# A change to a kernel

A Trainium2 kernel in raw Bass. Each change is traced through the code before it is run; then its result is given, and at the end why.

## The inputs

From the reference program:

~~~python
D_MODEL = 1024
BATCH = 1
SEQ = 512
DEPTH = 2
DEC_BATCH = 8
DEC_SEQ = 1
PAST_LEN = 2048
PAGE_SIZE = 128
N_MIXERS = 2
N_MLA_LAYERS = (DEPTH + 1) // 2
N_POOL_LAYERS = DEPTH // 2
EPS = 1e-6
N_HEADS = 8
QK_NOPE_DIM = 128
QK_ROPE_DIM = 64
V_HEAD_DIM = 128
Q_LORA_RANK = 384
KV_LORA_RANK = 256
CACHE_ROW = KV_LORA_RANK + QK_ROPE_DIM
ROPE_THETA = 10000.0
ATTN_SCALE = (QK_NOPE_DIM + QK_ROPE_DIM) ** -0.5
Q_BLOCK = 128
POOL_WINDOWS = (2, 4, 8, 16)
POOL_GROUPS = len(POOL_WINDOWS)
POOL_GROUP_DIM = D_MODEL // POOL_GROUPS
POOL_STATE_LEN = max(POOL_WINDOWS) - 1
PEER_HEADS = 8
PEER_N_KEYS = 128
PEER_N_EXPERTS = PEER_N_KEYS * PEER_N_KEYS
PEER_TOPK = 16
PEER_QUERY_DIM = 256
PEER_HALF = PEER_QUERY_DIM // 2
PEER_BLOCK = 128
PAGE_POOL_NUM = 5
PAGE_POOL_DEN = 4
kernel_name = 'hybrid_mla_pool_peer_adaln_step'
~~~

The reference program's inputs, by name, type and shape:

~~~text
x_prompt: float32 [1, 512, 1024]
x_sample: float32 [8, 1, 1024]
c_prompt: float32 [1, 1024]
c_sample: float32 [8, 1024]
cache_mla: float32 [1, 160, 128, 320]
state_pool: float32 [1, 8, 15, 1024]
page_table: int32 [8, 16]
norm_mix: float32 [2, 1024]
norm_ffn: float32 [2, 1024]
w_ada: float32 [2, 1024, 6144]
b_ada: float32 [2, 6144]
w_mla_in: float32 [1, 1024, 704]
g_q_lat: float32 [1, 384]
g_kv_lat: float32 [1, 256]
w_uq: float32 [1, 384, 1536]
w_uk: float32 [1, 256, 8, 128]
w_uv: float32 [1, 256, 8, 128]
g_qn_nope: float32 [1, 128]
g_qn_rope: float32 [1, 64]
g_kn_nope: float32 [1, 128]
g_kn_rope: float32 [1, 64]
w_mla_out: float32 [1, 1024, 1024]
w_pool: float32 [1, 4, 256, 256]
pool_scale: float32 [1, 1024]
w_peer_q: float32 [2, 1024, 2048]
peer_subkeys: float32 [2, 8, 2, 128, 128]
peer_u: float32 [2, 16384, 1024]
peer_v: float32 [2, 16384, 1024]
~~~

## The kernel

This version passes the check below. Parts that the changes do not touch are left out, as marked.

~~~python
from contextlib import ExitStack
import numpy as np
import concourse.bass as bass
from concourse import mybir
F32 = mybir.dt.float32
U32 = mybir.dt.uint32
I32 = mybir.dt.int32
ALU = mybir.AluOpType
ACT = mybir.ActivationFunctionType
AX_X = mybir.AxisListType.X
P = 128
D = 1024
# ... lines 13 to 17 left out
PAST = 2048
PAGE = 128
NPG = PAST // PAGE
DEPTH = 2
EPS = 1e-6
NH = 8
NOPE, ROPE, VD = 128, 64, 128
QH = NOPE + ROPE
QL, KL = 384, 256
QLC, KLC = QL // P, KL // P
ROW = KL + ROPE
ZW = QL + KL + ROPE
# ... lines 30 to 47 left out
UNIT = ADA // 4
UGRP = UNIT // 4
# ... lines 50 to 53 left out
def shape_constants():
    inv = (10000.0 ** (-np.arange(0, ROPE, 2) / ROPE)).astype(np.float32)
# ... lines 56 to 58 left out
    rot = np.zeros((P, NT + 1, 2, ROPE), np.float32)
# ... lines 60 to 79 left out
def decoder_step(nc, T, O):
    ctx = ExitStack()
    with ctx:
        def sb(name, shape, dt=F32):
            return ctx.enter_context(nc.sbuf_tensor(name, shape, dt))
        sems = {}
        def sem(name):
            if name not in sems:
                sems[name] = ctx.enter_context(nc.semaphore(name))
            return sems[name]
        ada_rows = nc.dram_tensor("ada_rows", (DEPTH, NC, ADA), F32, kind="Internal").ap()
        W = 12240
        x_tok = sb("x_tok", [P, NT + 1, D])
        big = sb("big", [P, 16384])
        ring = sb("ring", [P, 8, D])
        mod_mix = sb("mod_mix", [P, 3, D])
        mod_smp = sb("mod_smp", [P, 3, D])
        hT = sb("hT", [P, DC * P])
        hbuf = sb("hbuf", [P, 3, D])
        work = sb("work", [P, W])
        small = sb("small", [P, 2 * P + SROWS + NS + TOPK + HALF])
        tiny = sb("tiny", [P, 64])
        newton = sb("newton", [P, 48])
        ones = sb("ones", [P, P])
        ident = small[:, 0:P]
# ... lines 105 to 121 left out
        w_ukT = region(big, NH * KL, 16384).rearrange("p (h n) -> p h n", h=NH)
# ... lines 123 to 126 left out
        rows = region(work, (NT + 1) * ROW, W).rearrange("p (t n) -> p t n", t=NT + 1)
# ... lines 128 to 135 left out
        rot = sb("rot", [P, 2, ROPE])
        spare = mod_smp[:, :, :].rearrange("p m n -> p (m n)")
# ... lines 138 to 150 left out
        def mod_pieces(u, g):
            at, end, out = u * UNIT + g * UGRP, u * UNIT + (g + 1) * UGRP, []
            while at < end:
                k_ = at // D
                stop = min(end, (k_ + 1) * D)
# ... lines 156 to 159 left out
        rots = spare[:, rot_at:rot_at + NT * 2 * ROPE].rearrange("p (t a b) -> p t a b", t=NT, a=2)
        rot_of = lambda t: rots[:, t] if t < NT else rot[:, :, :]
        z_of = lambda t: z if t < NT else z_s
        h_of = lambda t: hbuf[:, 0, :] if t < NT else hbuf[:, 2, :]
        qs_of = lambda t: qs if t < NT else qs_s
        ks_of = lambda t: ks if t < NT else ks_s
        oT = hbuf[:, 2, :]
# ... lines 167 to 176 stand in the diff
        q_rot = keep[0:ROPE, 128:192]
        qnT_s = keep[:, 192:256]
        s_own = keep[0:1, 192:256]
        pos[0] = 0
        mod_ffn = region(work, 3 * D, W).rearrange("p (m n) -> p m n", m=3)
        h_keep = region(work, D, W)
        gain = h_keep
        diag = region(work, 2 * GRP * HALF, W).rearrange("p (b j n) -> p b j n", b=2, j=GRP)
        chosen = region(work, 2 * 2 * TOPK, W).rearrange("p (a k s) -> p a k s", a=2, k=2)
        work_slot = region(work, 2 * D, W)
        cached_all = region(work, 13 * ROW, W)
# ... lines 188 to 195 stand in the diff
        gate_s = region(work, TOPK // 2, W)
        vals = region(work, 2 * TOPK, W)
        idx = region(work, 2 * TOPK, W).bitcast(U32)
        idxf2 = [region(work, 2 * TOPK, W)]
# ... lines 200 to 211 left out
        kss = region(big, NPG * NH, 16384)
        krn = region(big, NPG * NH, 16384)
        krt = region(big, NPG * NH, 16384)
        sc_s = region(big, (NPG + 1) * NH, 16384).rearrange("p (g h) -> p g h", g=NPG + 1)
        ps_s = region(big, (NPG + 1) * NH, 16384).rearrange("p (g h) -> p g h", g=NPG + 1)
        ctx_s = region(big, KLC * NH * NS, 16384).rearrange("p (c h s) -> p c h s", c=KLC, h=NH)
        oT_s = region(big, NH * NS, 16384)
        pages = region(big, NS * NPG, 16384)[0:1].bitcast(I32)
# ... lines 220 to 246 left out
        hid_rep = mod_smp[:, 0:2, :]
# ... lines 248 to 252 left out
        pb = [ctx.enter_context(nc.psum_tensor(f"bank{i}", [P, 512], F32)) for i in range(8)]
# ... lines 254 to 294 left out
        page_turn, tail = {}, {}
        t_ = 2
        for r_ in range(NS):
            for g_ in range(NPG):
                while t_ in busy or t_ + 1 in busy:
                    t_ += 1
# ... lines 301 to 307 stand in the diff
        rank_turn = {ranks[k][0:2]: k for k in ranks if ranks[k][2] == 3}
        def pages_till(t):
            return sum(1 for k in page_turn if k < t)
        def scores_till(t):
            return sum(1 for q in range(NT) for h in range(PH) if head_turn(q, h) - 3 < t)
# ... lines 313 to 338 left out
        def _(sp):
            w = Turns(sp, "sp")
            def ld(dst, src, name):
                sp.dma_start(dst, src).then_inc(sem(name), 16)
            ld(small[:, :], T["small"], "consts_in")
            ld(hbuf[:, 0, 0:DC * NC].rearrange("p (c n) -> p c n", c=DC), T["cT"].rearrange("(c p) n -> p c n", p=P), "c_in")
            def mods(dst, l, first, who, n, norm, gain_=hT):
                for m, k in ((0, 1), (1, 0), (2, 2)):
                    cols = slice((first + k) * D, (first + k + 1) * D)
# ... lines 348 to 350 left out
            def sample_mods(l, first):
                for m, k in ((0, 1), (1, 0), (2, 2)):
                    ld(mod_smp[0:NS, m, :], ada_rows[l, 0:NS, (first + k) * D:(first + k + 1) * D], "smp_mods_in")
            def ada_slices(a, b):
                for n in range(a, b):
# ... lines 356 to 360 left out
                    if c < DC:
                        ld(ada_slot[n % ADA_SLOTS], T["w_ada"][l, c * P:(c + 1) * P, cols], f"ada_w_in{n % ADA_SLOTS}")
                    else:
                        ld(ada_slot[n % ADA_SLOTS][0:1, :], T["b_ada"][l:l + 1, cols], f"ada_w_in{n % ADA_SLOTS}")
# ... lines 365 to 367 left out
            mix_w = ((w_in, T["w_mla_in"][0]), (w_uq, T["w_uq"][0]), (w_uk, T["w_uk"][0].rearrange("c h d -> c (h d)")),
                     (w_uv, T["w_uv"][0].rearrange("c h d -> c (h d)")))
# ... lines 370 to 372 left out
            ld(x_tok[0:NS, NT, :], T["x_sample"].rearrange("b s d -> (b s) d"), "x_in0")
            ada_slices(ADA_SLOTS, NSLICE + 3)
            ld(x_tok[:, 0, :], T["x_prompt"][0, 0:P, :], "x_in0")
            sp.wait_ge(sem("c_act"), 1)
            ld(ks, T["norm_mix"][0].partition_broadcast(P), "x_in0")
# ... lines 378 to 383 left out
            for a, size in (("g_q_lat", QL), ("g_kv_lat", KL), ("g_kn_rope", ROPE), ("g_qn_nope", NOPE), ("g_qn_rope", ROPE), ("g_kn_nope", NOPE)):
                ld(gain_all[:, o:o + size], T[a][0].partition_broadcast(P), "gains_in")
                o += size
            ld(rot[:, :, :], T["rot"].rearrange("p (t a b) -> p t a b", t=NT + 1, a=2)[:, NT], "rot_in")
            ld(rots, T["rot"].rearrange("p (t a b) -> p t a b", t=NT + 1, a=2)[:, 0:NT], "rot_in")
# ... lines 389 to 393 left out
            for t in range(1, NT):
                ld(x_tok[:, t, :], T["x_prompt"][0, t * P:(t + 1) * P, :], "x_in")
# ... lines 396 to 398 left out
            ld(w_ukT, T["w_ukT"], "w_ukT_in")
            ada_slices(more + 3 * ADA_SLOTS, UNITS * NSLICE)
            for i, t in enumerate(mla_order):
                w.next("row_ready")
                n = tokens(t)
                if t < NT:
                    ld(O["rows_p"][0, 0, t * P:(t + 1) * P, :], rows[:, t, :], "rows_out")
                else:
                    ld(O["rows_s"].rearrange("l b s n -> (l b s) n"), rows[0:NS, NT, :], "rows_out")
                if i == 2:
                    w.next("own_ready")
                    ld(own_dram, tiny[0:NS, 40:48], "own_out")
# ... lines 411 to 413 left out
                    ld(w_out, T["w_mla_out"][0].rearrange("(c p) n -> p c n", p=P), "out_w_in")
                if i == NT:
                    sp.wait_ge(sem("hT_ps"), NT + 1)
                    for m, k in ((0, 1), (1, 0)):
                        ld(mod_first[:, m, :], ada_rows[0, NC - 1, (3 + k) * D:(4 + k) * D].partition_broadcast(P), "first_in")
            def load_head(l, i, h):
                ld(wk[i % 2], T["wk"][l, h], f"wk_in{i % 2}")
            sp.wait_ge(sem("z_ps"), NT + 1)
# ... lines 422 to 432 stand in the diff
            def sample_rows(l, first, norm):
                for m, k in ((0, 1), (1, 0), (2, 2)):
                    ld(mod_row[0:NS, m, :], ada_rows[l, 0:NS, (first + k) * D:(first + k + 1) * D], "smp_mods_in")
                ld(gain_row[0:NS, :], norm.partition_broadcast(NS), "smp_mods_in")
            def turn(t):
# ... lines 438 to 448 left out
                for n in (S0, S1):
                    for h in range(PH):
                        i = NT * PH + (n - S0) * PH + h
                        if t == smp_open[n] + 2 + 3 * h:
                            if h >= 2:
                                sp.wait_ge(sem("smp_sco_ps"), (n - S0) * PH + h - 1)
                            elif n == S0:
                                sp.wait_ge(sem("smp_out_ps"), 5)
                            else:
# ... lines 458 to 466 stand in the diff
                if t == -5:
                    sp.wait_ge(sem("x_mixed"), NT)
                    ld(pages, T["page_table"].rearrange("(a s) g -> a (s g)", a=1), "table_in")
                    mods(mod_ffn, 0, 3, "prompt", P, T["norm_ffn"][0], gain)
                    sp.wait_ge(sem("rows_out"), 16 * (NT + 1))
                    sp.wait_ge(sem("own_out"), 16)
# ... lines 473 to 479 stand in the diff
                    w.next("mods_set")
                    for m, k in ((0, 1), (1, 0)):
                        ld(mod_ffn[:, m, :], ada_rows[1, NC - 1, (3 + k) * D:(4 + k) * D].partition_broadcast(P), "mods_in")
                    ld(gain, T["norm_ffn"][1].partition_broadcast(P), "mods_in")
                if t == 70:
                    w.next("mods_set")
                for n in mix_at:
                    if t == mix_at[n] - 11:
# ... lines 488 to 490 left out
                        ld(hid[n % 4], T["norm_mix"][1].partition_broadcast(P), "mods_in")
                        sp.wait_ge(sem("sco_ps"), n // 2 * PH)
                        pooling_weights()
                    if t == mix_at[n] - 1:
                        sp.wait_ge(sem("choice_set"), n // 2 * 2 * PH)
                        ld(mod_pool[:, 2, :], ada_rows[1, NC - 1, 2 * D:3 * D].partition_broadcast(P), "pool_gain_in")
                        ld(gain_pool, T["pool_scale"][0].partition_broadcast(P), "pool_gain_in")
                    if t == mix_at[n] + 2:
                        w.next("mods_set")
                if t == out_turn - 2:
                    sp.wait_ge(sem("sco_ps"), NT * PH)
                    sp.wait_ge(sem("ctx_ps"), NS)
                    ld(w_uv_late, T["w_uv"][0].rearrange("(c p) h d -> p c (h d)", p=P), "smp_w_in0")
                    ld(mod_row[0:NS, 2, :], ada_rows[0, 0:NS, 2 * D:3 * D], "smp_gate_in")
                for i in range(4):
                    if t == out_turn - 2 + 2 * i:
                        if i:
                            sp.wait_ge(sem("smp_out_ps"), i)
                        ld(w_out_late[i], T["w_mla_out"][0, 2 * i * VD:2 * (i + 1) * VD].rearrange("(h p) n -> p h n", p=P), f"smp_w_in{(i + 1) % 2}")
# ... lines 510 to 512 left out
                if t == mix_at[6] + 4:
                    sp.wait_ge(sem("h_mix"), 4)
                    ld(O["pst_p"][0, 0], hid[3][P - STATE:P, :], "pst_out")
                if t == smp_open[S0] - 2:
                    sp.wait_ge(sem("smp_added"), 1)
                    sample_rows(0, 3, T["norm_ffn"][0])
                if t == opens[6] + 40:
                    sp.wait_ge(sem("smp_sco_ps"), PH)
                    pooling_weights()
                    ld(pool_gain_s[0:NS], T["pool_scale"][0].partition_broadcast(NS), "gain_s_in")
                    ld(state[0:NS * STATE], T["state_pool"].rearrange("l b r d -> (l b r) d"), "state_in")
                if t == opens[7] + 1:
                    sp.wait_ge(sem("x_routed"), 8)
                    sample_rows(1, 0, T["norm_mix"][1])
                if t == opens[7] + 4:
                    sp.wait_ge(sem("h_mix"), 5)
                    ld(O["pst_s"][0, :, STATE - 1, :], hid_s[0:NS, :], "pst_out")
                if t == opens[7] + 9:
                    sp.wait_ge(sem("x_pooled"), NT + 1)
                    sample_rows(1, 3, T["norm_ffn"][1])
                for n in (4, 5, 6, 7):
                    if t == opens[order[order.index(n) + 1]] + 1:
                        sp.wait_ge(sem("x_routed"), order.index(n) + 1)
                        ld(O["y_p"][0, (n - NT) * P:(n - NT + 1) * P, :], x_tok[:, n - NT, :], "y_out")
# ... lines 537 to 539 left out
            ld(O["y_s"].rearrange("b s d -> (b s) d"), x_tok[0:NS, NT, :], "y_out")
# ... lines 541 to 544 left out
        def _(pe):
            w = Turns(pe, "pe")
            mm = pe.matmul
# ... lines 548 to 551 left out
            def ada_slices(count):
                for _ in range(count):
# ... lines 554 to 562 left out
                    for g in range(4):
                        last = mm(ada_bank(u)[g * UROWS:(g + 1) * UROWS, 0:UGRP], cact[:, c, :] if c < DC else ones[0:1, 0:UROWS],
# ... lines 565 to 571 left out
            def spread_mods(u):
                pe.wait_ge(sem("ada_row"), u + 1)
                for j, (u_, g) in enumerate(spread_groups):
# ... lines 575 to 578 left out
                    mm(pb[2 + j % 3 * 2][:, 0:UGRP], ident[:, g * UROWS + NS:g * UROWS + NS + 1].to_broadcast([P, P]),
                       ada_stage[u], start=True, stop=True).then_inc(sem("bc_ps"), 1)
                    if j < SMP_GROUPS:
                        if j >= 3:
                            pe.wait_ge(sem("smp_dve"), j - 2)
                        mm(pb[3 + j % 3 * 2][0:NS, 0:UGRP], ident[:, g * UROWS:g * UROWS + NS],
# ... lines 585 to 590 left out
            def transpose_h(t, hb):
                n = tokens(t)
                w.next("h_ready")
                for c in range(DC):
                    k = c if n == NS else c % 4
                    last = pe.transpose(pb[4 + (c // 4 if n == P else 0)][:, k * n:k * n + n], hb[0:n, c * P:(c + 1) * P],
                                        ident[0:n, 0:n])
                last.then_inc(sem("hT_ps"), 1)
                ada_point()
            def latents(i):
# ... lines 601 to 612 left out
                for half in range(2):
                    if half:
                        ada_point()
                    for c in range(DC):
                        last = mm(pb[4 + half][0:n, 0:ZW // 2], hT[:, c * n:(c + 1) * n], w_in[:, c, half * ZW // 2:(half + 1) * ZW // 2],
                                  start=(c == 0), stop=(c == DC - 1))
                last.then_inc(sem("z_ps"), 1)
            def project(i):
# ... lines 621 to 632 left out
                for c in range(QLC):
                    pe.transpose(zq[:, c * n:(c + 1) * n], z_of(t)[0:n, c * P:(c + 1) * P], ident[0:n, 0:n])
                for c in range(KLC):
                    pe.transpose(zk[:, c * n:(c + 1) * n], rows[0:n, t, c * P:(c + 1) * P], ident[0:n, 0:n])
                pe.transpose(zk[0:ROPE, KLC * n:KLC * n + n], rows[0:n, t, KL:ROW], ident[0:n, 0:n])\
# ... lines 638 to 642 left out
                for b in range(3):
                    for c in range(QLC):
                        mm(pb[(2, 3, 6)[b]][0:n, :], cqT[:, c, 0:n], w_uq[:, c, b * 512:(b + 1) * 512], start=(c == 0), stop=(c == QLC - 1))
                ada_point()
                for b in range(2):
                    for c in range(KLC):
                        last = mm(pb[b][0:n, :], latT[:, c, 0:n], w_uk[:, c, b * 512:(b + 1) * 512], start=(c == 0), stop=(c == KLC - 1))
                last.then_inc(sem("qk_ps"), 1)
                if t < NT:
# ... lines 652 to 655 left out
                    for b, bank in enumerate(value_bank(t)):
                        for c in range(KLC):
                            last = mm(bank[:, :], latT[:, c, :], w_uv[:, c, b * 512:(b + 1) * 512], start=(c == 0), stop=(c == KLC - 1))
                    last.then_inc(sem("value_ps"), 1)
                ada_point()
            def turn_heads(i):
# ... lines 662 to 667 left out
                for h in range(NH):
                    pe.transpose(pb[(4 if i == 1 else 6) + h // 4][:, h % 4 * P:(h % 4 + 1) * P], q3[:, h, 0:NOPE], ident)
                    pe.transpose(pb[h // 4][0:ROPE, h % 4 * P:(h % 4 + 1) * P], q3[:, h, NOPE:QH], ident)
                    last = pe.transpose(pb[2 + h // 4][:, h % 4 * P:(h % 4 + 1) * P], ks[:, h * NOPE:(h + 1) * NOPE], ident)
                last.then_inc(sem("qkT_ps"), 1)
                ada_point()
            def sample_absorb():
# ... lines 675 to 679 left out
                for h in range(NH):
                    pe.transpose(pb[4][:, h * NS:(h + 1) * NS], q3[:, h, 0:NOPE], ident[0:n, 0:n])
                    last = pe.transpose(pb[5][0:ROPE, h * NS:(h + 1) * NS], q3[:, h, NOPE:QH], ident[0:n, 0:n])
# ... lines 683 to 685 left out
                for c in range(KLC):
                    for h in range(NH):
                        last = mm(pb[2][:, (c * NH + h) * NS:(c * NH + h + 1) * NS], w_ukT[:, h, c * P:(c + 1) * P],
# ... lines 689 to 691 left out
            def attend(t):
# ... lines 693 to 698 left out
                def scores(h):
                    bank = score_bank(h)
                    mm(bank[:, 0:keys], qnT[:, h * P:(h + 1) * P], knT[:, h, 0:keys], start=True, stop=False)
                    mm(bank[:, t * P:keys], ident, causal, start=False, stop=False)
                    mm(bank[:, 0:keys], qrT[0:ROPE, h * P:(h + 1) * P], krT[0:ROPE, 0:keys], start=False, stop=True)\
                        .then_inc(sem("s_ps"), 1)
                def probs_T(h):
                    w.next("p_norm")
                    for k in range(t + 1):
                        last = pe.transpose(pb[2 + h % 2 * 4][:, k * P:(k + 1) * P], probs[h % 3][:, k * P:(k + 1) * P], ident)
                    last.then_inc(sem("pT_ps"), 1)
                def head_out(h):
# ... lines 711 to 717 left out
                    for c in range(t + 1):
                        last = mm(pb[4 + h // 4][:, h % 4 * P:(h % 4 + 1) * P], values[c][:, h * VD:(h + 1) * VD],
# ... lines 720 to 728 left out
            def mix_out(t, b):
                if t == 0 and b == 0:
                    w.next("out_w_in", 16)
                for h in range(NH):
                    if h % 4 == 0 and b == 0:
                        pe.wait_ge(sem(f"o_ready{h // 4}"), t + 1)
                    last = mm(pb[4 + b][:, :], oT[:, h * P:(h + 1) * P], w_out[:, h, b * 512:(b + 1) * 512],
# ... lines 736 to 756 left out
            def turn_page(r, g):
                t = page_at[r, g] - 1
                no = r * NPG + g
                if g % PGRP == 0:
                    pe.wait_ge(sem(f"page_in{g // PGRP}"), 16 * PGRP * (r + 1))
# ... lines 762 to 774 stand in the diff
                       start=(c == 0), stop=(c == KLC - 1), skip_group_check=True)
                mm(pb[6][:, at + 8:at + 16], cachedT[0:ROPE, 2 * P:3 * P], q_rot[:, r * NH:(r + 1) * NH],
                   start=True, stop=True, skip_group_check=True)
                project_half(r, g, 0)
            def project_half(r, g, half):
                no = r * NPG + g
                if no:
                    pe.wait_ge(sem(f"k_squares{half}"), no)
                pe.wait_ge(sem("hT2_ready"), hiddens_till(page_at[r, g]))
                for c in range(KLC):
                    last = mm(pb[2 + half][:, :], cachedT[:, c * P:(c + 1) * P], w_uk[:, c, half * 512:(half + 1) * 512],
                              start=(c == 0), stop=(c == KLC - 1))
# ... lines 787 to 793 stand in the diff
            def context(r):
                pe.wait_ge(sem("p_sum"), r + 1)
# ... lines 796 to 806 stand in the diff
            def sample_heads():
                pe.wait_ge(sem("ctx_ready"), NS)
                pe.wait_ge(sem("smp_w_in0"), 16)
                for h in range(NH):
                    for c in range(KLC):
                        last = mm(pb[6][:, h * NS:(h + 1) * NS], w_uv_late[:, c, h * VD:(h + 1) * VD], ctx_s[:, c, h, :],
                                  start=(c == 0), stop=(c == KLC - 1))
                last.then_inc(sem("smp_out_ps"), 1)
            def sample_out(i):
                if i == 0:
                    pe.wait_ge(sem("smp_o_ready"), 1)
                    pe.wait_ge(sem("k_squares1"), NS * NPG)
                pe.wait_ge(sem(f"smp_w_in{(i + 1) % 2}"), 16 * (i // 2 + 1 + i % 2))
                for b in range(2):
                    for h in range(2):
                        last = mm(pb[2 + b][0:NS, :], oT_s[:, (2 * i + h) * NS:(2 * i + h + 1) * NS], w_out_late[i][:, h, b * 512:(b + 1) * 512],
                                  start=(i == 0 and h == 0), stop=(i == 3 and h == 1))
                last.then_inc(sem("smp_out_ps"), 1)
            def pool(n):
# ... lines 826 to 835 left out
                for c in range(DC):
                    ch = slice(c * P, (c + 1) * P)
                    if s:
                        out = pb[2][:, c * NS:(c + 1) * NS]
                        mm(out, state[0:NS * STATE, ch], bd[0:NS * STATE, 3, c // 2, 0:NS], start=True, stop=False)
                        last = mm(out, hb[0:NS, ch], bd[0:NS, 3, c // 2, NS:2 * NS], start=False, stop=True)
                    else:
                        out = pb[2 + c // 4][:, c % 4 * P:(c % 4 + 1) * P]
                        if n > 4:
                            mm(out, (h_keep if n == 6 else hid[(n - 1) % 4])[:, ch], bd[:, 2, c // 2, :], start=True, stop=False)
                        last = mm(out, hb[:, ch], bd[:, min(n - 4, 1), c // 2, :], start=(n == 4), stop=True)
                last.then_inc(sem("dT_ps"), 1)
            def pool_map(n):
# ... lines 849 to 852 left out
                for g in range(4):
                    for a in range(2):
                        c = 2 * g + a
                        last = mm(pb[g // 2][0:m, g % 2 * GD:(g % 2 + 1) * GD], dT[:, c * m:(c + 1) * m], w_pool[:, c, :],
                                  start=(a == 0), stop=(a == 1))
                last.then_inc(sem("map_ps"), 1)
                if n % 2:
                    w.mark(pe.transpose(pb[2][0:1, 0:1], ident[0:1, 0:1], ident[0:1, 0:1]), "mix_w_free")
            def hidden_T(n):
                m = outs_of(n)
                w.next("h_ready")
                if n < S0:
# ... lines 865 to 868 left out
                    for c in range(DC):
                        last = pe.transpose(pb[2 + c // 4][:, c % 4 * P:(c % 4 + 1) * P], hid[n % 4][:, c * P:(c + 1) * P], ident)
                else:
                    for c in range(DC):
                        last = pe.transpose(pb[2][:, c * NS:(c + 1) * NS], hid_s[0:NS, c * P:(c + 1) * P], ident[0:NS, 0:NS])
                last.then_inc(sem("hT2_ps"), 1)
            def queries(q, h, side):
                i = q * PH + h
                if side == 0:
# ... lines 878 to 880 left out
                    elif i:
                        pe.wait_ge(sem("qT_ready"), i)
                for c in range(DC):
                    last = mm(pb[0][:, side * 2 * P:(side + 1) * 2 * P], wk[i % 2][:, c * 2 * NK + side * NK:c * 2 * NK + (side + 1) * NK],
# ... lines 885 to 887 left out
            def key_scores(q, h):
# ... lines 889 to 894 left out
                for a in range(2):
                    for side in range(2):
                        last = mm(pb[1][:, (2 * a + side) * NK:(2 * a + side + 1) * NK], qT[:, side * 2 * P + a * P:side * 2 * P + (a + 1) * P],
                                  wk[i % 2][:, DC * 2 * NK + side * NK:DC * 2 * NK + (side + 1) * NK], start=True, stop=True, skip_group_check=True)
                last.then_inc(sem("sco_ps"), 1)
            def sample_queries(n, h):
# ... lines 901 to 904 left out
                for side in range(2):
                    for c in range(DC):
                        last = mm(pb[0][:, side * NS:(side + 1) * NS], wk[i % 2][:, c * 2 * NK + side * NK:c * 2 * NK + (side + 1) * NK],
                                  hTs[:, c * NS:(c + 1) * NS], start=(c == 0), stop=(c == DC - 1), skip_group_check=True)
                last.then_inc(sem("smp_q_ps"), 1)
            def sample_scores(n, h):
# ... lines 911 to 914 left out
                for side in range(2):
                    last = mm(pb[1 + 2 * side][0:SROWS, 0:NK], q_diag[:, (side * PH + h) * SROWS:(side * PH + h + 1) * SROWS],
                              wk[i % 2][:, DC * 2 * NK + side * NK:DC * 2 * NK + (side + 1) * NK], start=(h == 0), stop=(h == PH - 1))
                last.then_inc(sem("smp_sco_ps"), 1)
            def repeat_hidden(n):
# ... lines 920 to 922 left out
                for half in range(2):
                    for e in range(2):
                        last = mm(pb[2 + half][e * SROWS:(e + 1) * SROWS, :], sel[0:NS, :], hid_s[0:NS, half * 512:(half + 1) * 512],
                                  start=True, stop=True)
                last.then_inc(sem("rep_ps"), 1)
            def spread_hidden(n, g):
                if g:
                    pe.wait_ge(sem("spread_ready"), n + 1)
                elif n:
                    pe.wait_ge(sem("k_squares1"), pages_till(opens[n] - 2))
                for half in range(2):
                    for e in range(2):
                        last = mm(pb[2 + half][e * HALF:(e + 1) * HALF, :], ident[:, g * HALF:(g + 1) * HALF],
                                  hid[n % 4][:, half * 512:(half + 1) * 512], start=True, stop=True)
                last.then_inc(sem("spread_ps"), 1)
            def spread_choice(n, h):
# ... lines 939 to 943 left out
                for g in range(2 if n < S0 else 1):
                    for e in range(2):
                        last = mm(pb[1][e * HALF:(e + 1) * HALF, g * TOPK:(g + 1) * TOPK].rearrange("p (k s) -> p k s", k=2),
                                  ident[0:ranked_rows(n), g * HALF:(g + 1) * HALF], chosen[0:ranked_rows(n), n % 2, :, e * 8:(e + 1) * 8], start=True, stop=True)
                last.then_inc(sem("choice_ps"), 1)
            def background(t):
# ... lines 950 to 976 left out
                for r in range(NS):
                    if t == tail[r] + 1:
                        spread_max(r)
                    if t == tail[r] + 2:
                        spread_max2(r)
                    if t == tail[r] + 4:
                        context(r)
                    if t == tail[r] + 6:
# ... lines 985 to 1007 left out
            def expert_turn(t):
# ... lines 1009 to 1014 left out
                for half in range(2):
                    for j in range(GRP):
                        s = slot[(t * GRP + j) % SLOTS]
                        out = ybank(i)[half][j * HALF:(j + 1) * HALF, :] if n < S0 else ybank(i)[half][0:m, :]
                        last = mm(out, diag[:, t % 2, j, 0:min(m, HALF)], s[:, D + half * 512:D + (half + 1) * 512],
# ... lines 1020 to 1037 left out
        def _(act):
# ... lines 1039 to 1172 left out
            def copy_page(r, g):
                act.wait_ge(sem("page_ps"), r * NPG + g + 1)
                act.activation(cachedT[:, 0:256], pb[7][:, 0:256], ACT.Copy)
                act.activation(cachedT[0:ROPE, 256:384], pb[7][0:ROPE, 256:384], ACT.Copy).then_inc(sem("pageT"), 1)
            def square_page(r, g, half):
                act.wait_ge(sem(f"kk_ps{half}"), r * NPG + g + 1)
# ... lines 1179 to 1183 left out
            def exp_scores(r):
                act.wait_ge(sem("s_shift"), r + 1)
                act.activation(ps_s[:, :, :], sc_s[:, :, :], ACT.Exp).then_inc(sem("ps_ready"), 1)
# ... lines 1187 to 1351 left out
        def _(dve):
# ... lines 1353 to 1406 left out
            def heads_norm(i, part):
# ... lines 1408 to 1429 left out
                elif part == 3:
# ... lines 1431 to 1433 left out
                elif part == 4:
                    d(tt(q3[:, :, NOPE:QH], q3[:, :, NOPE:QH], heads(16, ROPE), ALU.mult))
                    d(tt(q3[:, :, NOPE:QH], q3[:, :, NOPE:QH], over_heads(gqr, ROPE), ALU.mult))
                    m = [sq[0:n, k * 512:(k + 1) * 512].rearrange("p (h d) -> p h d", h=NH) for k in range(2)]
                    for k in range(2):
                        d(tt(m[k], q3[:, :, NOPE:QH], rt[0:n, k, :].unsqueeze(1).to_broadcast([n, NH, ROPE]), ALU.mult))
# ... lines 1440 to 1442 left out
            def own_scores():
# ... lines 1444 to 1447 left out
                d(dve.tensor_reduce(tiny[0:n, 32:40], sq[0:n, 0:D].rearrange("p (h d) -> p h d", h=NH), AX_X, ALU.add))
                d(tt(sq[0:n, 0:512].rearrange("p (h d) -> p h d", h=NH), q3[:, :, NOPE:QH],
                     rows[0:n, NT, KL:ROW].unsqueeze(1).to_broadcast([n, NH, ROPE]), ALU.mult))
                d(dve.tensor_reduce(tiny[0:n, 40:48], sq[0:n, 0:512].rearrange("p (h d) -> p h d", h=NH), AX_X, ALU.add))
                d(tt(tiny[0:n, 40:48], tiny[0:n, 40:48], tiny[0:n, 32:40], ALU.add), "own_ready")
            def rank(n, h, part, between=lambda: None):
# ... lines 1454 to 1497 left out
                elif part == 1:
# ... lines 1499 to 1501 left out
                elif part == 2:
# ... lines 1503 to 1509 left out
                else:
# ... lines 1511 to 1516 left out
                    first = w.given["rank_step"]
# ... lines 1518 to 1520 left out
                    for k in sides:
                        need(first + 1 + k)
                        step(tt(hot[k], hot[k], idxf[0:m, k * TOPK:(k + 1) * TOPK].unsqueeze(1).to_broadcast([m, TOPK, TOPK]), ALU.mult))
                    for k in sides:
                        need(first + 3 + k)
                        step(dve.tensor_reduce(e_side[0:m, k * TOPK:(k + 1) * TOPK], hot[k], AX_X, ALU.add))
                    need(first + 5)
                    e(ts(e_side[0:m, 0:TOPK], e_side[0:m, 0:TOPK], float(NK), float(l * NK * NK), ALU.mult, ALU.add))
                    e_dst, g_dst = chosen[0:m, n % 2, 0, :], chosen[0:m, n % 2, 1, :]
                    need(first + 6)
# ... lines 1531 to 1534 left out
            def attend(t):
                keys = (t + 1) * P
                def row_max(h):
                    w.next("s_ps")
                    b = score_bank(h)
                    d(dve.tensor_reduce(tiny[:, 60:61], b[:, 0:keys], AX_X, ALU.max))
                    d(ts(tiny[:, 56 + h % 2:57 + h % 2], tiny[:, 60:61], -1.0, None, ALU.mult), "s_neg")
# ... lines 1542 to 1546 left out
                for h in range(NH):
                    w.next("p_ready")
                    d(dve.reciprocal(tiny[:, 61:62], tiny[:, 58 + h % 2:59 + h % 2]))
                    d(ts(probs[h % 3][:, 0:keys], probs[h % 3][:, 0:keys], tiny[:, 61:62], None, ALU.mult), "p_norm")
# ... lines 1551 to 1575 left out
            def sample_mod(j):
                u, g = spread_groups[j]
                dve.wait_ge(sem("smp_ps"), j + 1)
                for m, to, at, size in mod_pieces(u, g):
                    if m < 2:
                        last = dve.tensor_copy(mod_smp[0:NS, m, to:to + size], pb[3 + j % 3 * 2][0:NS, at:at + size])
# ... lines 1582 to 1588 left out
            d(stt(mod_smp[0:NS, 0, :], mod_smp[0:NS, 0, :], 1.0, ks[0:NS, :], ALU.add, ALU.mult), "smp_mods_set")
            norm_scale(x_tok[:, NT, :], h_of(NT), mod_smp, NS, 2)
# ... lines 1591 to 1597 left out
            d(stt(sq[:, 0:NOPE], ident, 1.0, gqn, ALU.mult, ALU.mult, accum_out=q_gain))
# ... lines 1599 to 1626 left out
            d(dve.memset(cached_own, 0.0), "smp_clear")
# ... lines 1628 to 1639 left out
            def final_scores(r):
                dve.wait_ge(sem("k_squares1"), r * NPG + NPG)
# ... lines 1642 to 1646 left out
                both = pb[6][:, 0:256].rearrange("p (g a h) -> p g a h", g=NPG, a=2)
                e(tt(sc_s[:, 0:NPG, :], both[:, :, 0, :], krn[:, :].rearrange("p (g h) -> p g h", g=NPG), ALU.mult))
                e(tt(sc_s[:, 0:NPG, :], sc_s[:, 0:NPG, :], both[:, :, 1, :], ALU.add))
                e(ts(sc_s[0:1, NPG, :], s_own[:, r * NH:(r + 1) * NH], 1.0, None, ALU.mult))
                e(dve.tensor_reduce(tiny[:, 8:8 + NH], sc_s[:, :, :].rearrange("p g h -> p h g"), AX_X, ALU.max), "s_max")
# ... lines 1652 to 1658 stand in the diff
                dve.wait_ge(sem("maxb_ps"), r + 1)
                tt(sc_s[:, :, :], sc_s[:, :, :], pb[6][:, P:P + NH].unsqueeze(1).to_broadcast([P, NPG + 1, NH]), ALU.subtract)\
                    .then_inc(sem("s_shift"), 1)
            def sums(r):
                dve.wait_ge(sem("ps_ready"), r + 1)
                dve.tensor_reduce(tiny[:, 24:24 + NH], ps_s[:, :, :].rearrange("p g h -> p h g"), AX_X, ALU.add).then_inc(sem("p_sum"), 1)
            def contexts(r):
                dve.wait_ge(sem("ctx_ps"), r + 1)
                dve.reciprocal(tiny[0:NH, 32:33], pb[6][0:NH, 144:145]).then_inc(sem("smp_tail"), 1)
                dve.wait_ge(sem("smp_tail"), r * 2 + 2)
                for c in range(KLC):
                    last = ts(ctx_n[c][0:NH, :], pb[6][0:NH, 160 + c * P:160 + (c + 1) * P], tiny[0:NH, 32:33], None, ALU.mult)
                last.then_inc(sem("ctx_norm"), 1)
            def keep_context(r):
                dve.wait_ge(sem("ctx_cols"), r + 1)
                ts(ctx_s[:, :, :, r:r + 1].rearrange("p c h s -> p c (h s)"), pb[6][:, 432:432 + 2 * NH].rearrange("p (c h) -> p c h", c=KLC),
                   1.0, None, ALU.mult).then_inc(sem("ctx_ready"), 1)
# ... lines 1676 to 1707 left out
            def background(t):
# ... lines 1709 to 1755 left out
                for r in range(NS):
                    if t == tail[r]:
                        final_scores(r)
                    if t == tail[r] + 1:
                        top(r)
                    if t == tail[r] + 2:
                        shift(r)
                    if t == tail[r] + 3:
                        sums(r)
                    if t == tail[r] + 5:
                        contexts(r)
                    if t == tail[r] + 6:
# ... lines 1768 to 1807 left out
_INS = ["x_prompt", "x_sample", "cache_mla", "state_pool", "page_table", "norm_mix", "norm_ffn", "w_ada", "b_ada", "w_mla_in",
        "g_q_lat", "g_kv_lat", "w_uq", "w_uk", "w_uv", "g_qn_nope", "g_qn_rope", "g_kn_nope", "g_kn_rope", "w_mla_out",
        "w_pool", "pool_scale"]
_OUTS = [("y_p", (1, SEQ, D)), ("y_s", (NS, 1, D)), ("rows_p", (1, 1, SEQ, ROW)), ("rows_s", (1, NS, 1, ROW)),
         ("pst_p", (1, 1, STATE, D)), ("pst_s", (1, NS, STATE, D))]
# ... lines 1813 to 1819 stand in the diff
    heads = np.asarray(inputs["w_peer_q"]).reshape(DEPTH, DC, P, PH, 2 * NK)
    heads = np.transpose(heads, (0, 3, 2, 1, 4)).reshape(DEPTH, PH, P, DC * 2 * NK)
    keys = np.transpose(inputs["peer_subkeys"], (0, 1, 4, 2, 3)).reshape(DEPTH, PH, PEER_HALF, 2 * NK)
    host["wk"] = np.ascontiguousarray(np.concatenate([heads, keys], axis=-1))
    host["uv"] = np.ascontiguousarray(np.concatenate([inputs["peer_u"], inputs["peer_v"]], axis=-1))
    host.update(shape_constants())
    arrays, T, O = {}, {}, {}
    for name, a in host.items():
        arrays["in_" + name] = a
        T[name] = nc.dram_tensor("in_" + name, a.shape, mybir.dt.from_np(a.dtype), kind="ExternalInput").ap()
    for name, shape in _OUTS:
        O[name] = nc.dram_tensor("out_" + name, shape, F32, kind="ExternalOutput").ap()
    decoder_step(nc, T, O)
    r = run_bass_kernel_spmd(nc, [arrays], core_ids=[0])
    return tuple(r.results[0]["out_" + name] for name, _ in _OUTS)
~~~

## The check

Each version is built for the chip and then run in the instruction-level simulator with its race detector on. The run must end, and the outputs must be finite and agree with the reference within bounds. A version can fail by a data race, a semaphore race, a deadlock, NaN or inf, wrong values, a read of memory that it has not written, or a refusal by the build. The simulator fills memory that was never written with NaN and refuses most reads of bytes that still belong to an earlier tile.

## Change 1, to the kernel above

~~~diff
--- before.py
+++ after.py
@@ -167,10 +167,11 @@
         latT_at = NH * SEQ + SEQ + (NT + 1) * ROW
         probs = [hT[:, 0:SEQ], hT[:, SEQ:2 * SEQ], work[:, latT_at:latT_at + SEQ]]
         score_bank = lambda h: pb[(0, 1, 3)[h % 3]]
-        PGRP = 4
+        PGRP, EARLY = 4, 9
         HEAD_PARTS, HEAD_STEP = (3, 3, 0), (2, 2, 1)
         q_gain = tiny[:, 50:51]
         keep = sb("keep", [P, 256])
+        pages_ahead = sb("pages_ahead", [P, 3 * D])
         own_dram = nc.dram_tensor("own_scores", (NS, NH), F32, kind="Internal").ap()
         cact = work[:, W - DC * UROWS - 80:W - 80].rearrange("p (c n) -> p c n", c=DC)
         q_abs = keep[:, 0:128].rearrange("p (c m) -> p c m", c=KLC)
@@ -188,8 +189,10 @@
         cached_own = region(work, KL, W)
         mod_row = cached_all[:, 0:3 * D].rearrange("p (m n) -> p m n", m=3)
         gain_row = cached_all[:, 3 * D:4 * D]
-        cached = [cached_all[:, g * ROW:(g + 1) * ROW] for g in range(13)]
-        cached += [mod_smp[:, 2, g * ROW:(g + 1) * ROW] for g in range(3)]
+        page_slots = [cached_all[:, g * ROW:(g + 1) * ROW] for g in range(13)]
+        page_slots += [mod_smp[:, 2, g * ROW:(g + 1) * ROW] for g in range(3)]
+        page_slots += [pages_ahead[:, g * ROW:(g + 1) * ROW] for g in range(EARLY)]
+        cached = lambda r, g: page_slots[(r * NPG + g) % len(page_slots)]
         expert = [region(work, KK, W).bitcast(U32) for _ in range(NT)]
         gate = [region(work, KK, W) for _ in range(NT)]
         expert_s = region(work, TOPK // 2, W).bitcast(U32)
@@ -301,7 +304,7 @@
                 page_turn[t_] = (r_, g_)
                 t_ += 2
             tail[r_] = t_
-            t_ += 7
+            t_ += 2
         out_turn = max(tail[NS - 1] + 7, head_turn(3, PH - 1) + 1)
         assert out_turn + 10 < smp_open[S0], out_turn
         page_at = {page_turn[k]: k for k in page_turn}
@@ -422,11 +425,12 @@
             ld(gain_first, T["norm_ffn"][0].partition_broadcast(P), "first_in")
             load_head(0, 0, 0)
             sp.wait_ge(sem("first_set"), 1)
-            def load_pages(r):
-                for g in range(NPG):
+            def load_pages(r, first, end):
+                for g in range(first, end):
                     page = sp.value_load(pages[0:1, r * NPG + g:r * NPG + g + 1], min_val=0, max_val=T["cache_mla"].shape[1] - 1)
-                    ld(cached[g], T["cache_mla"][0, bass.ds(page, 1)].rearrange("a p n -> (a p) n"), f"page_in{g // PGRP}")
-                ld(cached_own[0:1, :], O["rows_s"][0, r:r + 1, 0, 0:KL], f"page_in{NPG // PGRP}")
+                    ld(cached(r, g), T["cache_mla"][0, bass.ds(page, 1)].rearrange("a p n -> (a p) n"), f"page_in{g // PGRP}")
+                if end == NPG:
+                    ld(cached_own[0:1, :], O["rows_s"][0, r:r + 1, 0, 0:KL], f"page_in{NPG // PGRP}")
             def pooling_weights():
                 ld(band.rearrange("p (k n) -> p k n", k=16), T["band"].rearrange("p (k n) -> p k n", k=16), "pool_in")
                 ld(w_pool, T["w_pool"][0].rearrange("g (a p) n -> p (g a) n", p=P), "pool_in")
@@ -458,9 +462,13 @@
                                 sp.wait_ge(sem("mix_w_free"), 3)
                             load_head(layer_of(n), i, h)
                 for r in range(1, NS):
-                    if t == tail[r - 1] + 4:
+                    if t == tail[r - 1] - 8:
+                        if r >= 2:
+                            sp.wait_ge(sem("ctx_ps"), r - 1)
+                        load_pages(r, 0, EARLY)
+                    if t == tail[r - 1] + 5:
                         sp.wait_ge(sem("ctx_ps"), r)
-                        load_pages(r)
+                        load_pages(r, EARLY, NPG)
                 if t == AHEAD:
                     sp.wait_ge(sem("o_ps"), 2 * NT)
                     load_head(0, 1, 1)
@@ -473,7 +481,7 @@
                     ld(s_own, own_dram.rearrange("(a s) h -> a (s h)", a=1), "own_in")
                     w.next("smp_clear")
                     w.next("table_in", 16)
-                    load_pages(0)
+                    load_pages(0, 0, NPG)
                     ld(O["pst_s"][0, :, 0:STATE - 1, :], T["state_pool"][0, :, 1:STATE, :], "state_out")
                 if t == 47:
                     sp.wait_ge(sem("hT2_ps"), NT)
@@ -762,13 +770,21 @@
                 if no:
                     pe.wait_ge(sem("pageT"), no)
                 for c in range(KLC):
-                    pe.transpose(pb[7][:, c * P:(c + 1) * P], cached[g][:, c * P:(c + 1) * P], ident)
-                pe.transpose(pb[7][0:ROPE, 2 * P:3 * P], cached[g][:, KL:ROW], ident).then_inc(sem("page_ps"), 1)
+                    pe.transpose(pb[7][:, c * P:(c + 1) * P], cached(r, g)[:, c * P:(c + 1) * P], ident)
+                pe.transpose(pb[7][0:ROPE, 2 * P:3 * P], cached(r, g)[:, KL:ROW], ident).then_inc(sem("page_ps"), 1)
             def project_page(r, g):
                 no = r * NPG + g
                 pe.wait_ge(sem("pageT"), no + 1)
-                if g == 0 and r:
-                    pe.wait_ge(sem("ctx_ready"), r)
+                if r:
+                    gone = page_at[r, g] - tail[r - 1]
+                    if gone >= 7:
+                        pe.wait_ge(sem("ctx_ready"), r)
+                    elif gone >= 5:
+                        pe.wait_ge(sem("ctx_norm"), r)
+                    elif gone >= 3:
+                        pe.wait_ge(sem("s_shift"), r)
+                    else:
+                        pe.wait_ge(sem("max_diag"), r)
                 at = g * 16
                 for c in range(KLC):
                     mm(pb[6][:, at:at + 8], cachedT[:, c * P:(c + 1) * P], q_abs[:, c, r * NH:(r + 1) * NH],
@@ -787,7 +803,7 @@
                 last.then_inc(sem(f"kk_ps{half}"), 1)
             def spread_max(r):
                 pe.wait_ge(sem("s_max"), r + 1)
-                pe.transpose(pb[6][0:NH, 0:P], tiny[:, 8:8 + NH], ident).then_inc(sem("max_ps"), 1)
+                pe.transpose(pb[6][0:NH, 2 * P:3 * P], tiny[:, 8:8 + NH], ident).then_inc(sem("max_ps"), 1)
             def spread_max2(r):
                 pe.wait_ge(sem("max_diag"), r + 1)
                 mm(pb[6][:, P:P + NH], ones[0:NH, :], tiny[0:NH, 16:16 + NH], start=True, stop=True).then_inc(sem("maxb_ps"), 1)
@@ -796,11 +812,13 @@
                 mm(pb[6][0:NH, 144:145], tiny[:, 24:24 + NH], ones[:, 0:1], start=True, stop=True)
                 pe.wait_ge(sem(f"page_in{NPG // PGRP}"), 16 * (r + 1))
                 for g in range(NPG + 1):
-                    last = mm(pb[6][0:NH, 160:160 + KL], ps_s[:, g, :], cached[g][:, 0:KL] if g < NPG else cached_own, start=(g == 0), stop=(g == NPG))
+                    last = mm(pb[6][0:NH, 160:160 + KL], ps_s[:, g, :], cached(r, g)[:, 0:KL] if g < NPG else cached_own, start=(g == 0), stop=(g == NPG))
                 last.then_inc(sem("ctx_ps"), 1)
             def context_cols(r):
                 pe.wait_ge(sem("ctx_norm"), r + 1)
                 pe.sem_inc(sem("wait_done"), 1)
+                if r:
+                    pe.wait_ge(sem("ctx_ready"), r)
                 for c in range(KLC):
                     last = pe.transpose(pb[6][:, 432 + c * NH:432 + (c + 1) * NH], ctx_n[c][0:NH, :], ident[0:NH, 0:NH])
                 last.then_inc(sem("ctx_cols"), 1)
@@ -1652,7 +1670,7 @@
                 assert at[0] == LINKS
             def top(r):
                 dve.wait_ge(sem("max_ps"), r + 1)
-                dve.tensor_reduce(tiny[0:NH, 34:35], pb[6][0:NH, 0:P], AX_X, ALU.max).then_inc(sem("smp_tail"), 1)
+                dve.tensor_reduce(tiny[0:NH, 34:35], pb[6][0:NH, 2 * P:3 * P], AX_X, ALU.max).then_inc(sem("smp_tail"), 1)
                 dve.wait_ge(sem("smp_tail"), r * 2 + 1)
                 ts(tiny[0:NH, 16:24], ident[0:NH, 0:NH], tiny[0:NH, 34:35], None, ALU.mult).then_inc(sem("max_diag"), 1)
             def shift(r):
@@ -1813,7 +1831,7 @@
 def kernel(**inputs):
     import concourse.bacc as bacc
     from concourse.bass_utils import run_bass_kernel_spmd
-    nc = bacc.Bacc("TRN2", target_bir_lowering=False, num_devices=1)
+    nc = bacc.Bacc("TRN2", target_bir_lowering=False, num_devices=1, dynamic_dma_scratch_size=4096)
     host = {name: np.ascontiguousarray(inputs[name]) for name in _INS}
     host["cT"] = np.ascontiguousarray(np.concatenate([inputs["c_sample"], inputs["c_prompt"]], axis=0).T)
     host["w_ukT"] = np.ascontiguousarray(np.transpose(inputs["w_uk"][0], (2, 1, 0)))
~~~

### Trace

1. Hunks in order.
 - Constants: `EARLY = 9`; new SBUF tensor `pages_ahead` [P, 3072] F32.
 - `cached` becomes a function over 25 slots: 13 in `cached_all`, 3 in `mod_smp`, 9 in `pages_ahead`.
 - `t_ += 7` becomes `t_ += 2` after each row's tail.
 - `load_pages` takes a range; `cached_own` is loaded only when `end == NPG`.
 - SP: pages 0..8 of row r load at `tail[r-1] - 8`, pages 9..15 at `tail[r-1] + 5`. Row 0 loads whole. Semaphores `page_in0..4`, `ctx_ps`.
 - PE `turn_page`: `cached(r, g)`, bank 7.
 - PE `project_page`: a wait chosen by `gone`, bank 6.
 - `spread_max`/`top`: bank 6 columns 0:128 become 256:384.
 - `context`: slot names. `context_cols`: new `ctx_ready` wait.
 - `dynamic_dma_scratch_size=4096`.

2. Space. `pages_ahead` adds 3·1024·4 = 12288 bytes per partition. The Trainium skill puts the descriptor scratch at 16 KiB per partition, so 4096 frees 16384 − 4096 = 12288. The net is zero, and the kernel before fitted. Nine slots use 9·320 = 2880 of 3072 columns; three in `mod_smp` use 960 of 1024; thirteen in `cached_all` use 4160 = 13·ROW. What the smaller ring demands of the gathers on the Pool queue depends on lines left out.

3. Are slots overwritten while in use? The slot is (16r + g) mod 25.
 - Row 0: 0..15. Row 1 early: 16..24, never used before, so no wait is needed for `r = 1`. Row 1 rest: indices 25..31, slots 0..6, row 0's, after `ctx_ps >= 1`.
 - Row 2 early: 32..40, slots 7..15, row 0's; the wait is `ctx_ps >= r - 1 = 1`. Row 2 rest: 41..47, slots 16..22, row 1's, after `ctx_ps >= 2`.
 - Row 3 early: 48..56, slots 23, 24, 0..6, row 1's, after `ctx_ps >= 2`.
 - Row 7, if NS = 8: 112..127, slots 12..24 and 0..2; its early part 12..20 held row 5's indices 87..95, freed by `ctx_ps >= 6`.
 `context(r)` reads all slots of row r and increments `ctx_ps` on its last matmul, which ends last. The reuse is covered. The later `mod_row` load comes after `ctx_ps >= NS`.

4. `cached_own` is loaded with the second part, after `ctx_ps >= r`; `context` waits `page_in4 >= 16*(r+1)`. Both calls that end at NPG include it. Its count stays one per row.

5. Page counts. `page_in0` and `page_in1` get four early increments each; `page_in2` gets g = 8 early and 9..11 late; `page_in3` is all late. `turn_page` at g = 8 waits 64(r+1), so it needs all four. Its turn is at least tail+2+16−1 = tail+17, after the load at tail+5.

6. Can row r's early DMAs satisfy row r−1's wait? Before, SP waited `ctx_ps >= r`, which follows all page waits of row r−1. Now the early load at `tail[r-1] - 8` waits only `ctx_ps >= r - 1`. PE's last relevant wait of row r−1 is on `page_in2` at g = 8, at about tail[r−1] − 17 or earlier. An order from PE turn −17 to SP turn −8 must come from another SP wait between. The head loads in `turn` carry such waits (`sco_ps` and the like), but their prompt part and `head_turn` are left out. If one falls there, the wait is passed; if none does, a g = 8 increment of row r could stand in for a missing row r−1 increment. The printed lines do not settle it; this remains the largest risk.

7. Bank 6 columns. Scores of page g sit at 16g..16g+15. The next row's page 0 can arrive at gone = 2, page 1 at 4, page 2 at 6, page 8 at 18 or more. Tail work uses 128:136, 144, 160:416, 256:384 and 432:448. Pages reaching column 128 come at gone >= 18, after `ctx_ready`. The new maximum at 256:384 does not destroy early pages. It is read by `top` before `context` writes 160:416, since `context` waits `p_sum`.

8. Bank 6 in time, PE writes against DVE reads.
 - gone = 2: waits `max_diag >= r`, row r−1's own. That follows `s_max`, so all reads in `final_scores`, and the reduce in `top` through `smp_tail`. The following `shift` reads 128:136 after `maxb_ps`. If the projection precedes `spread_max2` in its turn, queue order has it done before `maxb_ps`. The call position lies in left-out lines.
 - gone = 3 or 4: waits `s_shift`, so that read is over. The next reader, `contexts`, starts only after `ctx_ps`, issued at tail+4.
 - gone = 5 or 6: waits `ctx_norm`, whose increment is on the last of the reads in `contexts`; `reciprocal` precedes it through `smp_tail`.
 - gone >= 7: waits `ctx_ready`, after `keep_context`.
 At gone = 4 or 6 the same call order question arises, with tail work last in the printed part of `background`; that fits the thresholds.

9. Accumulate bits. A `start` clears bits of the bank for its quadrants, not data. Projection, `context` and `context_cols` are each whole groups issued without another group between, so no open sum loses its bit.

10. Are `kss`, `krn`, `sc_s` of row r−1 overwritten? Squares of the new row need `kk_ps`, which follows `project_half`, issued after the `max_diag` wait; `final_scores` has then read its squares. `sc_s` is rewritten about 32 turns later. The one copy `cachedT` is still guarded by PE order ahead of `page_ps`: the last half of page 15 precedes the next `turn_page`.

11. Deadlock. At tail+2 PE waits `max_diag`, from DVE turn tail+1, which needs `spread_max` at tail+1. At gone 3 it waits `shift`, fed by `spread_max2` at tail+2. At 5 it waits `contexts`, fed by `context` at tail+4. Every producer's input is earlier on PE. The added `ctx_ready >= r` in `context_cols(r)` refers to the previous row: no cycle.

12. Weighing. Slots, bytes, columns and waits by `gone` match exactly. The riskiest new access is the early page load: its memory is closed by `sp.wait_ge(sem("ctx_ps"), r - 1)`, while the semaphore order of step 6 hangs on head-load waits not printed. No fault follows from the printed lines, so the forecast is a pass, with a semaphore race as the main alternative.

Verdict before the run: it passes the check (chance of passing: 60 in 100).

### Result

The version failed with a semaphore race.

~~~text
SemaphoreRace: PE (I-7070) waits for semaphore $171 page_in1 >= 384, which can be met by SP (I-1516) (incremented it to 336), SP (I-1530) (incremented it to 352), SP (I-1544) (incremented it to 368), SP (I-1558) (incremented it to 384) and also by SP (I-1530) (incremented it to 352), SP (I-1544) (incremented it to 368), SP (I-1558) (incremented it to 384), SP (I-1747) (incremented it to 400): on hardware the wait may pass after either.
~~~

## Trying a fix

Step 6 found this race, on `page_in2`. Here PE's `page_in1 >= 384` is row 5's wait, 64·6; SP's 336 to 384 are row 5's pages, 400 row 6's early page 4. SP can issue early loads after PE's last affected wait, at g = 8; one `page_ps` wait covers three semaphores.

~~~diff
--- before.py
+++ after.py
@@ -466,4 +466,5 @@
                         if r >= 2:
                             sp.wait_ge(sem("ctx_ps"), r - 1)
+                        sp.wait_ge(sem("page_ps"), (r - 1) * NPG + EARLY)
                         load_pages(r, 0, EARLY)
                     if t == tail[r - 1] + 5:
~~~

The ninth `page_ps` increment of row r-1 follows PE's waits at g = 0, 4 and 8, so every early increment now comes after them. That page's turn lies at least 17 turns before the tail, ahead of the load at `tail[r-1] - 8`, so a deadlock is unlikely. Nothing is added to memory or counts. The main remaining risk is the order of bank 6 calls within a turn, at gone = 2 and 4, which the race may have hidden. Chance of passing: 80 in 100.

The patched version passed the check.

The run confirms that the added `page_ps` wait removes the race and that no second fault hid behind it in this check; the patched version was not run on a chip. The argument against a deadlock reads the turn of page 8 from `t = page_at[r, g] - 1`, since the call of `turn_page` is left out, as is that of `project_page` on which the order in bank 6 rests; the run settles both for this check only. The patch cures the fault. It gives up SP's freedom to issue row r's early loads before PE has transposed page 8 of row r-1. SP could instead wait, before those loads, for row r-1's full counts on `page_in0`, `page_in1` and `page_in2`.

## Why change 1 failed

Among equal DMA increments like these, one that a wait did not count is safe only when ordered after that wait, or after the increments it counted; the message reports one ordered after neither. Before the change SP waited `ctx_ps >= r` before any load of row r, and `context(r - 1)` follows row r-1's page waits. A chip could be harmed too: the Trainium skill's DMA page reports stale reads on trn2 when two DMAs in flight share a semaphore.

The trace in hindsight. Step 6 asked the right question, named the mechanism and then left it open: "The printed lines do not settle it". Step 12 turned that into a pass, resting the order on head-load waits that are not printed. The guard had to be shown for each row.

The check on printed lines is short. For `page_in1`, row r-1's wait comes in PE turn `tail[r - 2] + 9` or later, while SP's only guard written for this load, `sp.wait_ge(sem("ctx_ps"), r - 1)`, reflects `context(r - 2)` at `tail[r - 2] + 4`. The guard precedes the wait it should follow, and `context(r - 2)` waits for none of row r-1's `page_in1` loads, so the increments that the wait counts are not ordered before it either. For r of 2 or more, the second load of row r-1 already waits for that same `ctx_ps` value, so the guard adds nothing new before the early load; for r = 1 there is none. Other SP waits in the left-out lines could still have given an order; the message shows that none did for row 5's wait.

Step 6 also spelled out the danger only for page 8 on `page_in2`, though step 5 had counted four early increments each on `page_in0` and `page_in1`. Step 3's memory argument stands: free slots say nothing about who may meet a count.

To carry over. When DMA loads on a shared counting semaphore are moved earlier, check for each round that the new increments are ordered, directly or through other engines, after the consumer's last wait on that semaphore in the previous round, or after all the increments which that wait counted; a guard that frees the buffer need not give this order.
